# A change to a kernel

A Trainium2 kernel in Tile. Each change is traced through the code before it is run; then its result is given, and at the end why.

## The inputs

From the reference program:

~~~python
D_MODEL = 1024
BATCH = 1
SEQ = 256
DEPTH = 1
HEAD_DIM = 64
N_MOBA_HEADS = 8
N_FOX_HEADS = 8
MOBA_WIDTH = N_MOBA_HEADS * HEAD_DIM
FOX_WIDTH = N_FOX_HEADS * HEAD_DIM
MOBA_BLOCK = 256
MOBA_TOPK = 3
Q_CHUNK = 128
ROPE_THETA = 500000.0
ROPE_DIM = HEAD_DIM // 4
D_FF = 11 * D_MODEL // 4
CONV_WIDTH = 3
NORM_EPS = 1e-6
N_BRANCH = 2
NEG_INF = -1e30
IN_SPLITS = (MOBA_WIDTH, MOBA_WIDTH, MOBA_WIDTH, FOX_WIDTH, FOX_WIDTH, FOX_WIDTH, N_FOX_HEADS, N_BRANCH * D_MODEL)
IN_COLS = sum(IN_SPLITS)
kernel_name = "hybrid_moba_fox_gated_convffn"
_drawn_inputs = setup_inputs
def setup_inputs(seed: int = 0) -> dict:
    key = jax.random.key(seed)
    ks = jax.random.split(key, 18)
    f32 = jnp.float32
    def nrm(k, shape, scale):
        return jax.random.normal(k, shape, f32) * scale
    def gain(k, shape):
        return 1.0 + 0.02 * jax.random.normal(k, shape, f32)
    return {
        "x": nrm(ks[0], (BATCH, SEQ, D_MODEL), 1.0),
        "attn_norm_g": gain(ks[1], (DEPTH, D_MODEL)),
        "w_in": nrm(ks[2], (DEPTH, D_MODEL, IN_COLS), D_MODEL ** -0.5),
        "b_forget": nrm(ks[3], (DEPTH, N_FOX_HEADS), 0.1),
        "b_gate": nrm(ks[4], (DEPTH, N_BRANCH, D_MODEL), 0.1),
        "moba_q_norm_g": gain(ks[5], (DEPTH, HEAD_DIM)),
        "moba_k_norm_g": gain(ks[6], (DEPTH, HEAD_DIM)),
        "fox_q_norm_g": gain(ks[7], (DEPTH, HEAD_DIM)),
        "fox_k_norm_g": gain(ks[8], (DEPTH, HEAD_DIM)),
        "w_branch_moba": nrm(ks[9], (DEPTH, MOBA_WIDTH, D_MODEL), MOBA_WIDTH ** -0.5),
        "w_branch_fox": nrm(ks[10], (DEPTH, FOX_WIDTH, D_MODEL), FOX_WIDTH ** -0.5),
        "w_out": nrm(ks[11], (DEPTH, D_MODEL, D_MODEL), D_MODEL ** -0.5),
        "ffn_norm_g": gain(ks[12], (DEPTH, D_MODEL)),
        "w_ffn_up": nrm(ks[13], (DEPTH, D_MODEL, 2 * D_FF), D_MODEL ** -0.5),
        "ffn_conv_w": nrm(ks[14], (DEPTH, CONV_WIDTH, D_FF), CONV_WIDTH ** -0.5),
        "ffn_conv_b": nrm(ks[15], (DEPTH, D_FF), 0.02),
        "w_ffn_down": nrm(ks[16], (DEPTH, D_FF, D_MODEL), D_FF ** -0.5),
    }
def setup_inputs(seed=0):
    import zlib
    import numpy as np
    out = dict(_drawn_inputs(seed))
    spreads = {}
    factors = {'attn_norm_g': 4.832,
     'b_forget': 3.153,
     'b_gate': 3.687,
     'moba_q_norm_g': 8.0,
     'moba_k_norm_g': 8.0,
     'fox_q_norm_g': 8.0,
     'fox_k_norm_g': 8.0,
     'ffn_norm_g': 4.056,
     'ffn_conv_b': 5.646}
    for name, (base, spread) in spreads.items():
        noise = np.random.default_rng([zlib.crc32(name.encode()), seed]).standard_normal(out[name].shape)
        drawn = base * np.exp(spread * noise) if base else spread * noise
        out[name] = __import__('jax').numpy.asarray(drawn.astype(out[name].dtype))
    for name, factor in factors.items():
        out[name] = (out[name] * factor).astype(out[name].dtype)
    return out
~~~

## The kernel

This version passes the check below.

~~~python
from contextlib import ExitStack
import numpy as np
import concourse.bass as bass
import concourse.tile as tile
from concourse import mybir
from concourse._compat import with_exitstack
F32 = mybir.dt.float32
F32R = mybir.dt.float32r
BF16 = mybir.dt.bfloat16
AF = mybir.ActivationFunctionType
ALU = mybir.AluOpType
AX = mybir.AxisListType
PSUM = bass.MemoryType.PSUM
DRAM = bass.MemoryType.DRAM
P = 128
S = 256
NT = 2
D = 1024
KT = D // P
HD = 64
NH = 8
W4 = 512
DFF = 2816
NF = DFF // P
EPS = 1e-6
BIG = 1e30
HALF = 8
RB, HB, AHEAD = 3, 6, 5
NWARM = 9
SOON = 45
GAPS = (160, 96)
QUARTERS = ((0, 1), (3, 2))
HX = S + 8
HEADW = HX + 2 * W4
C_G2, C_BG, C_CW, C_CB, C_QG, C_BF, C_GR = 0, 8, 24, 90, 112, 116, 124
C_END = 156
@with_exitstack
def decoder_block(ctx, tc, a, out):
    nc = tc.nc
    sb = ctx.enter_context(tc.tile_pool(name="sb", bufs=1))
    ps = ctx.enter_context(tc.tile_pool(name="ps", bufs=1, space=PSUM))
    dr = ctx.enter_context(tc.tile_pool(name="dr", bufs=1, space=DRAM))
    ctx.enter_context(tc.manual_schedule(engines={mybir.EngineType.PE}))
    def T(shape, tag, bufs=1, dt=F32):
        return sb.tile(shape, dt, tag=tag, bufs=bufs, name=tag)
    def flip(a):
        return a.rearrange("p (h c) -> p h c", h=2)[:, ::-1]
    def bank():
        return ps.tile([P, 512], F32, tag="bank", bufs=8, name="bank")
    def gap(tag, n):
        nc.gpsimd.memset(T([P, n // 4], tag), 0.0)
    def T16(n, tag, dt=F32R):
        t = T([P, n * S + 64], tag, 1, dt)
        return t[:, 4:4 + n * S].rearrange("p (k t) -> p k t", k=n)
    gap("gap0", GAPS[0])
    for tag in ("whi", "wlo"):
        T([P, 1088], tag, HB, F32R)
    gap("gap1", GAPS[1])
    for tag in ("xh", "xl", "oh", "ol"):
        T16(KT, tag)
    for tag in ("qT", "kT", "aT"):
        T16(4, tag)
    nc.scalar.preload_act_table_set("natural_log_exp_and_others")
    chunks = [("qkv", m, h) for m in range(4) for h in range(2)]
    chunks += [("wg", c) for c in range(KT)]
    chunks += [("wb", c) for c in range(4)]
    chunks += [("wo", c) for c in range(4)]
    for j in range(NF // 2):
        chunks += [("wu", 2 * j), ("wu", 2 * j + 1)]
        if j > 0:
            chunks.append(("wd", j - 1))
    chunks.append(("wd", NF // 2 - 1))
    units = [(("head", k), 0) for k in range(KT)] + [(c, h) for c in chunks for h in range(2)]
    pos = {u: i for i, u in enumerate(units)}
    split = {}
    loads = {}
    rs_done = []
    state = {"next": 0, "raw": None}
    def after(i, j):
        tc.add_manual_dep(i.ins, j.ins.name, mybir.DependencyInfo(mybir.DependencyClass.NoSync, mybir.DependencyReason.DATA), reason="order")
    def load(upto):
        while state["next"] <= min(upto, len(units) - 1):
            c, h = units[state["next"]]
            if c[0] == "head":
                k = c[1]
                if k < 2:
                    raw = gates[:, 4 * k:4 * k + 4].rearrange("p a b t -> p (a b t)")
                    for s0, s1 in ((0, HX + W4), (HX + W4, HEADW)):
                        loads[c] = nc.sync.dma_start(raw[:, s0:s1], a["head"][k][:, s0:s1])
                    x, g, raw = raw[:, 0:S], raw[:, S:S + 1], raw[:, HX:HEADW]
                    nc.gpsimd.tensor_copy(xT[:, k], x)
                else:
                    if k % 2 == 0:
                        state["raw"] = T([P, 2048], "raw", RB)
                    raw = state["raw"][:, k % 2 * 1024:(k % 2 + 1) * 1024]
                    x, g = xT[:, k], g1[:, k:k + 1]
                    nc.sync.dma_start(x, a["head"][k][:, 0:S])
                    loads[c] = nc.sync.dma_start(raw, a["head"][k][:, HX:HEADW])
                xlo = split_x(k, x, g)
                at, n = 44, 2 if k < 2 else 1
            else:
                at, n = 44 if c[0] == "qkv" else 0, 1
                if h == 0:
                    src = a[c[0]]
                    for j in c[1:]:
                        src = src[j]
                    state["raw"] = T([P, 2048], "raw", RB)
                    loads[c] = nc.sync.dma_start(state["raw"], src)
                raw = state["raw"][:, h * 1024:(h + 1) * 1024]
            hi = T([P, 1088], "whi", HB, F32R)[:, at:at + 1024]
            lo = T([P, 1088], "wlo", HB, F32R)[:, at:at + 1024]
            w = 1024 // n
            for j in range(n):
                s = slice(j * w, (j + 1) * w)
                i = nc.scalar.activation(hi[:, s], raw[:, s], AF.Copy)
                d = nc.vector.tensor_tensor(lo[:, s], raw[:, s], hi[:, s].bitcast(F32), op=ALU.subtract)
                if (c, h) == (("qkv", 0, 1), 0):
                    after(i, rs_done[0])
                    after(d, rs_done[1])
                if c[0] == "head" and j == 0:
                    after(d, xlo)
            if c[0] == "head":
                square_x(k, x, i)
            split[c, h] = (hi, lo)
            state["next"] += 1
    def use(c, h):
        load(min(pos[c, h] + AHEAD, KT + 1) if c[0] == "head" else pos[c, h] + AHEAD)
        return split.pop((c, h))
    gates = T([P, KT, 2, S], "gates")
    sm = T([P, C_END], "sm")
    g1 = T([P, KT], "g1")
    nc.scalar.dma_start(g1, a["g1"])
    def col(c, n=1):
        return sm[:, c:c + n]
    xT = T([P, KT, S], "xT")
    xh = T16(KT, "xh")
    xl = T16(KT, "xl")
    xss = T([P, 2, S], "xss")
    xsq = []
    def split_x(k, x, g):
        if k < 2:
            nc.vector.tensor_scalar_mul(xh[:, k], x, g)
        else:
            nc.scalar.activation(xh[:, k], x, AF.Copy, scale=g)
        return nc.vector.scalar_tensor_tensor(xl[:, k], x, g, xh[:, k].bitcast(F32), op0=ALU.mult, op1=ALU.subtract)
    def square_x(k, x, i):
        sq = T([P, 512], "sq", 2)[:, 0:S]
        after(nc.scalar.activation(sq, x, AF.Square), i)
        if k == 1:
            nc.gpsimd.tensor_tensor(xss[:, 1], xsq[0], sq, op=ALU.add)
        elif k > 1:
            nc.gpsimd.tensor_tensor(xss[:, k % 2], xss[:, (k + 1) % 2], sq, op=ALU.add)
        xsq.append(sq)
    warm = nc.const_aps.tensor(1.0, (P, 512), BF16)
    wp = bank()
    for j in range(NWARM):
        nc.tensor.matmul(wp, warm[:, 0:P], warm, start=True, stop=True)
    load(5)
    ones1 = T([P, 1], "ones1")
    nc.vector.memset(ones1, 1.0)
    cst = T([P, 840], "cst")
    ident = cst[:, 0:128]
    ones = cst[:, 256:384]
    mask3 = cst[:, 384:768]
    cos2 = cst[:, 768:832].rearrange("p (t c) -> p t c", t=NT)
    sel = cst[:, 832:840]
    wfr = T([P, KT, NH], "wfr")
    wfg = T([P, KT, 32], "wfg")
    nc.gpsimd.memset(wfg, 0.0)
    gq = T([P, 2], "gq")
    def tables():
        for t, n in ((sm, "smalls"), (cst, "consts"), (wfr, "wf")):
            after(nc.sync.dma_start(t, a[n]), loads["head", KT - 1])
        nc.gpsimd.memset(sel_wide.bitcast(F32), 0.0)
        nc.gpsimd.tensor_copy(sel_wide[:, 0:NH], sel)
        nc.vector.tensor_scalar_mul(gq, sm[:, C_QG:C_QG + 4:2], -HD ** -0.5)
        nc.vector.tensor_tensor(wfg[:, :, 0:NH], wfr, g1[:, :, None].to_broadcast([P, KT, NH]), op=ALU.mult)
    def rsqrt_mean(dst, ss, n, shape, tag, bufs=2):
        w = T([P, 3] + shape, tag, bufs)
        v, y, t = w[:, 0], w[:, 1], w[:, 2]
        nc.vector.tensor_scalar(v, ss, 1.0 / n, EPS, op0=ALU.mult, op1=ALU.add)
        i = nc.scalar.activation(t, v, AF.Ln), nc.scalar.activation(y, t, AF.Exp, scale=-0.5)
        nc.vector.scalar_tensor_tensor(t, v, -0.5, y, op0=ALU.mult, op1=ALU.mult)
        nc.vector.tensor_tensor(t, t, y, op=ALU.mult)
        d = nc.vector.scalar_tensor_tensor(dst, t, 1.5, y, op0=ALU.add, op1=ALU.mult)
        return i + (d,)
    rsw = T([P, 32], "rsw")
    nc.gpsimd.memset(rsw, 0.0)
    rs = rsw[:, 0:NT]
    rsB = T([P, S], "rsB")
    rope = []
    flat = T16(4, "aT")
    sel_wide = flat[:, 2, 0:P]
    def norm1():
        ssp = bank()
        for t in range(NT):
            nc.tensor.matmul(ssp[:, t:t + 1], xss[:, 1, t * P:(t + 1) * P], ones1, start=True, stop=True)
        rs_done.extend(rsqrt_mean(rs, ssp[:, 0:NT], D, [NT], "rsv")[1:])
        rsT = T([P, 32], "rsT")
        nc.vector.transpose(rsT, rsw)
        rd = dr.tile([NT, P], F32, name="rd")
        for t in range(NT):
            nc.gpsimd.dma_start(rd[t].rearrange("(i p) -> i p", p=32), rsT[t:P:32])
        nc.gpsimd.dma_start(rsB, bass.AP(tensor=rd.tensor, offset=rd.offset, ap=[[0, P], [1, S]]))
        for i in range(2):
            gr = sm[:, C_GR + 16 * i:C_GR + 16 * (i + 1)][:, None, :].to_broadcast([P, NT, 16])
            rc = T([P, NT, 16], f"rc{i}")
            rsn = T([P, NT, 16], f"rsn{i}")
            nc.vector.tensor_tensor(rc, cos2[:, :, 0:16], gr, op=ALU.mult)
            nc.vector.tensor_tensor(rsn, cos2[:, :, 16:32], gr, op=ALU.mult)
            rope.append((rc, rsn))
    V = T([P, NT, 2 * W4], "V")
    def project_qk(k, pts):
        wh, wl = use(("head", k), 0)
        for m, pt in enumerate(pts):
            rh, rl = wh[:, m * W4:(m + 1) * W4], wl[:, m * W4:(m + 1) * W4]
            for i, (lhs, rhs) in enumerate(((xh, rh), (xl, rh), (xh, rl))):
                for t in range(NT):
                    nc.tensor.matmul(pt[t], lhs[:, k, t * P:(t + 1) * P], rhs, start=(k == 0 and i == 0), stop=(k == KT - 1 and i == 2))
    def project(m, pt, h, between=None):
        for hh in range(2):
            if hh and between:
                between()
            wh, wl = use(("qkv", m - 2, h), hh)
            turns = [(k2, i, t) for k2 in range(2) for i in range(3) for t in range(NT)]
            if h == 0 and hh == 0:
                turns.sort(key=lambda x: x[2])
            for k2, i, t in turns:
                k = 4 * h + 2 * hh + k2
                c = slice(k2 * 512, (k2 + 1) * 512)
                lhs, rhs = ((xh, wh), (xl, wh), (xh, wl))[i]
                nc.tensor.matmul(pt[t], lhs[:, k, t * P:(t + 1) * P], rhs[:, c], start=(k == 0 and i == 0), stop=(k == KT - 1 and i == 2))
    def finish_v(pt, m):
        c = slice(m * W4, (m + 1) * W4)
        nc.scalar.activation(V[:, 0, c], pt[0], AF.Copy, scale=rs[:, 0:1])
        for r, q in (halves, halves[::-1]):
            nc.scalar.activation(V[r, 1, c], pt[1][q], AF.Copy, scale=rs[q, 1:2])
    def finish_qk(br, pts):
        n = len(pts)
        ss = T([P, 2, NT, NH], "ss", 2)[:, 0:n]
        for m, (isk, pt) in enumerate(pts):
            for t in range(NT):
                sq = T([P, W4], "sq", 2)
                nc.scalar.activation(sq, pt[t], AF.Square, scale=rs[:, t:t + 1])
                nc.vector.tensor_reduce(ss[:, m, t], sq.rearrange("p (h d) -> p h d", h=NH), axis=AX.X, op=ALU.add)
        f = T([P, 2, NT, NH], "qf", 2)[:, 0:n]
        rsqrt_mean(f.rearrange("p m t h -> p (m t h)"), ss.rearrange("p m t h -> p (m t h)"), HD, [n * NT * NH], "qfv")
        nc.vector.tensor_tensor(f, f, rs[:, None, :, None].to_broadcast([P, n, NT, NH]), op=ALU.mult)
        qns = []
        for m, (isk, pt) in enumerate(pts):
            qn = T([P, NT, NH, HD], "qn", 2)
            qns.append(qn)
            for t in range(NT):
                nc.vector.tensor_tensor(qn[:, t], pt[t].rearrange("p (h d) -> p h d", h=NH),
                                        f[:, m, t, :, None].to_broadcast([P, NH, HD]), op=ALU.mult)
            if br == 0:
                rc, rsn = rope[isk]
                p1 = T([P, NT, NH, 16], "p1", 1)
                p2 = T([P, NT, NH, 16], "p2", 1)
                x16 = qn[:, :, :, 0:16]
                nc.vector.tensor_tensor(p1, x16, rc[:, :, None, :].to_broadcast([P, NT, NH, 16]), op=ALU.mult)
                nc.vector.tensor_tensor(p2, x16, rsn[:, :, None, :].to_broadcast([P, NT, NH, 16]), op=ALU.mult)
                nc.vector.tensor_tensor(qn[:, :, :, 0:8], p1[:, :, :, 0:8], p2[:, :, :, 8:16], op=ALU.add)
                nc.vector.tensor_tensor(qn[:, :, :, 8:16], p1[:, :, :, 8:16], p2[:, :, :, 0:8], op=ALU.add)
        return qns
    qT = T16(4, "qT", F32)
    kT = T16(4, "kT", F32)
    halves = (slice(0, HD), slice(HD, P))
    def turn_qk(qn, br, isk):
        g = col(C_QG + 2 * br + 1) if isk else gq[:, br:br + 1]
        tp = banks()
        for t in range(NT):
            for b in range(4):
                for h, r in enumerate(halves):
                    src = qn[r, t, 2 * b:2 * b + 2].rearrange("p h d -> p (h d)")
                    nc.tensor.transpose(tp[h][:, (4 * t + b) * HD:(4 * t + b + 1) * HD], src, ident[r, r])
        dst = (kT if isk else qT).rearrange("p b (m c) -> p m b c", m=4)
        places = (slice(2, 0, -1), slice(3, None, -3)) if isk else (slice(0, 4, 2), slice(1, 4, 2))
        for h in range(2):
            src = tp[h].rearrange("p (t b c) -> p t b c", t=NT, b=4)
            nc.scalar.activation(dst[:, places[h]], src, AF.Copy, scale=g)
    bias = T([P, NH, 384], "bias")
    cc = T([P, NT, NH], "cc")
    cW = T([32, S], "cW")
    nc.gpsimd.memset(cW, 0.0)
    cT = cW[0:NH]
    cU = T([32, S], "cU")
    fg = {}
    def forget_a():
        fp = bank()
        for k in range(KT):
            r = slice(32 * (k % 4), 32 * (k % 4 + 1))
            nc.tensor.matmul(fp[r, :S], wfg[:, k], xT[:, k], start=(k < 4), stop=(k >= 4))
        nc.scalar.activation(flat[:, 0], fp[:, :S], AF.Copy)
        nc.vector.tensor_tensor(flat[:, 1], fp[:, :S], flat[:, 0].bitcast(F32), op=ALU.subtract)
    def row(i):
        return gates[:NH, i // 2, i % 2]
    def forget_b():
        ft = bank()[:, 0:S]
        for i in range(2):
            nc.tensor.matmul(ft, sel_wide, flat[:, i], start=(i == 0), stop=(i == 1))
        nc.vector.tensor_tensor(row(1), ft[:NH], rsB[:NH], op=ALU.mult)
    def forget_chain(done):
        bf = col(C_BF)[:NH]
        z, az, e, u, l, d, r = (row(i) for i in range(1, 8))
        nc.scalar.activation(az, z, AF.Abs, bias=bf)
        nc.scalar.activation(e, az, AF.Exp, scale=-1.0)
        nc.vector.tensor_scalar_add(u, e, 1.0)
        nc.scalar.activation(l, u, AF.Ln)
        nc.scalar.activation(r, l, AF.Exp, scale=-1.0)
        nc.vector.scalar_tensor_tensor(d, u, -1.0, e, op0=ALU.add, op1=ALU.subtract)
        nc.gpsimd.tensor_tensor(d, d, r, op=ALU.mult)
        nc.gpsimd.tensor_tensor(l, l, d, op=ALU.subtract)
        nc.vector.tensor_scalar(z, z, bf, 0.0, op0=ALU.add, op1=ALU.min)
        nc.gpsimd.tensor_tensor(z, z, l, op=ALU.subtract)
        scan = nc.vector.tensor_tensor_scan(cT, nc.const_aps.tensor(1.0, (NH, S), F32), z, 0.0, ALU.mult, ALU.add)
        after(scan, done)
        cd = dr.tile([NH, S], F32, name="cd")
        nc.gpsimd.dma_start(cd, cT)
        cB = gates[:, 4:].rearrange("p a b t -> p (a b) t")
        nc.gpsimd.dma_start(cB, bass.AP(tensor=cd.tensor, offset=cd.offset, ap=[[0, P], [S, NH], [1, S]]))
        fg.update(cB=cB)
        nc.vector.transpose(cU, cW)
        turned = cU.rearrange("p (i h) -> p i h", h=32)
        for i in range(4):
            step = 6 if i < 2 else 2
            nc.gpsimd.tensor_copy(cc[32 * i:32 * (i + 1)], turned[:, i:i + step + 1:step, 0:NH])
    def forget_bias(done):
        for j, (kb, t) in enumerate([(0, 0), (1, 1), (0, 1)]):
            dst = bias[:, :, j * P:(j + 1) * P]
            src = fg["cB"][:, :, kb * P:(kb + 1) * P]
            if kb:
                d4, src = (v.rearrange("p n (h c) -> p n h c", h=2) for v in (dst, src))
                i = nc.vector.tensor_tensor(d4, src[:, :, ::-1], cc[:, t, :, None, None].to_broadcast([P, NH, 2, HD]), op=ALU.subtract)
                after(i, done)
            else:
                i = nc.vector.tensor_tensor(dst, src, cc[:, t, :, None].to_broadcast([P, NH, P]), op=ALU.subtract)
                after(i, done)
            if j != 2:
                nc.vector.tensor_tensor(dst, dst, mask3[:, None, j * P:(j + 1) * P].to_broadcast([P, NH, P]), op=ALU.add)
    oh = T16(KT, "oh")
    ol = T16(KT, "ol")
    probs = {}
    last_exp = []
    def scores(br):
        sps = [banks() for _ in range(3)]
        at = [((0, 0), (0, P)), ((0, 3 * P), (1, 0)), ((2, 0), (1, S)), ((2, P), (2, S))]
        def piece(n, t, j):
            b, o = at[n][t]
            return sps[b][j][:, o:o + (t + 1) * P]
        for n, pair in enumerate(range(4)):
            for t in range(NT):
                for c, q in enumerate(QUARTERS[t]):
                    seen, unseen = (slice(0, (q + 1) * HD), slice((q + 1) * HD, P)) if t == 0 else (slice((3 - q) * HD, S), slice(0, (3 - q) * HD))
                    keys = slice(seen.start + (1 - t) * P, seen.stop + (1 - t) * P)
                    for j, r in enumerate(halves):
                        nc.tensor.matmul(piece(n, t, j)[halves[c], seen], qT[r, pair, q * HD:(q + 1) * HD], kT[r, pair, keys], start=True, stop=True)
                    if q % 2 == 0:
                        for j, r in enumerate(halves):
                            nc.tensor.matmul(piece(n, t, j)[halves[c], unseen], warm[r, 0:HD], warm[r, 0:HD], start=True, stop=True)
        return [[[piece(n, t, j) for t in range(NT)] for j in range(2)] for n in range(4)]
    def softmax(br, pair, sps):
        s = T([P, 2, 384], "s", 4)
        nm = T([P, 2, 2], "nm", 4)
        l = T([P, 2, 2], "l", 4)
        for j in range(2):
            h = 2 * pair + j
            sp = sps[j]
            for i, c in enumerate((slice(0, 128), slice(128, 384))):
                nc.vector.tensor_tensor_reduce(s[:, j, c], sp[i], mask3[:, c] if br == 0 else bias[:, h, c],
                                               scale=1.0, scalar=3e38, op0=ALU.add, op1=ALU.min, accum_out=nm[:, j, i:i + 1])
            for i, c in enumerate((slice(0, 128), slice(128, 384))):
                last_exp[:] = [nc.scalar.activation(s[:, j, c], s[:, j, c], AF.Exp, scale=-1.0, bias=nm[:, j, i:i + 1], accum_out=l[:, j, i:i + 1])]
        r = T([P, 2, 2], "r", 4)
        nc.vector.reciprocal(r, l)
        for j in range(2):
            for i, c in enumerate((slice(0, 128), slice(128, 384))):
                n = nc.vector.tensor_scalar_mul(s[:, j, c], s[:, j, c], r[:, j, i:i + 1])
        probs[br, pair] = s
        return n
    def turn(br):
        pT = T([P, 4, 2, 384], "pT")
        tps = [banks() for _ in range(3)]
        for g in range(24):
            pair, j, b = g // 6, g // 3 % 2, g % 3
            s = probs[br, pair]
            for h, r in enumerate(halves):
                nc.tensor.transpose(tps[g // 8][h][:, g % 8 * HD:(g % 8 + 1) * HD], s[r, j, b * P:(b + 1) * P], ident[r, r])
        dst = pT.rearrange("p q j (b h c) -> p h (q j b) c", b=3, h=2)
        for i in range(3):
            for h in range(2):
                nc.scalar.activation(dst[:, h, 8 * i:8 * i + 8], tps[i][h].rearrange("p (g c) -> p g c", g=8), AF.Copy)
        for pair in range(4):
            probs[br, pair] = pT[:, pair]
    def values(br):
        ops = banks()
        o4 = [o.rearrange("p (h b t) -> p h b t", h=2, b=4) for o in ops]
        def product(o, r, k, b, c, pair, j, start, stop):
            vc = br * W4 + (2 * pair + j) * HD
            p = probs[br, pair][:, j, b * P:(b + 1) * P]
            p = flip(p) if b else p.rearrange("p (h c) -> p h c", h=2)
            nc.tensor.matmul(o, V[r, k, vc:vc + HD], p[r, c], start=start, stop=stop)
        one, two, both, full = slice(0, 1), slice(1, 2), slice(0, 2), slice(0, P)
        for i, k, b, c in ((0, 0, 0, two), (1, 0, 2, both), (1, 1, 1, two)):
            for pair in range(4):
                for j, m in enumerate(halves):
                    product(o4[i][m, c, pair], full, k, b, c, pair, j, b != 1 and pair == 0, False)
        for pair in range(4):
            for j, m in enumerate(halves):
                product(o4[0][m, 0, pair], halves[0], 0, 0, one, pair, j, False, pair == 3)
                product(o4[1][m, 0, pair], halves[1], 1, 1, one, pair, j, False, pair == 3)
        b = slice(4 * br, 4 * br + 4)
        for i in range(2):
            h, l = (v[:, b, i * P:(i + 1) * P].rearrange("p b (h t) -> p h b t", h=2) for v in (oh, ol))
            nc.scalar.activation(h, o4[i], AF.Copy)
            nc.vector.tensor_tensor(l, o4[i], h.bitcast(F32), op=ALU.subtract)
    def twin(kind, c, dst, mh, ml, late=False, between=None):
        for h in range(2):
            wh, wl = use((kind, c), h)
            turns = [(i, k4) for k4 in range(4) for i in range(2)] if late and h else [(i, k4) for i in range(2) for k4 in range(4)]
            for i, k4 in turns:
                o = dst[:, i * S:(i + 1) * S]
                k = 4 * h + k4
                w = slice(k4 * 256 + i * P, k4 * 256 + (i + 1) * P)
                nc.tensor.matmul(o, wh[:, w], mh[:, k], start=(k == 0 and i == 0), stop=False)
                nc.tensor.matmul(o, wh[:, w], ml[:, k], start=False, stop=False)
                nc.tensor.matmul(o, wl[:, w], mh[:, k], start=False, stop=(k == KT - 1 and i == 1))
                if h and between and (i, k4) == turns[0]:
                    between()
    def gate(c):
        gp = bank()
        twin("wg", c, gp, xh, xl)
        nc.vector.tensor_tensor(gates[:, c], gp.rearrange("p (b t) -> p b t", b=2), rsB[:, None, :].to_broadcast([P, 2, S]), op=ALU.mult)
    def gate_sigmoid(c):
        for br in range(2):
            i = nc.scalar.activation(gates[:, c, br], gates[:, c, br], AF.Sigmoid, bias=col(C_BG + br * KT + c))
            after(i, last_exp[0])
        return i
    def soon():
        return tc.high_priority(offset=SOON)
    def banks():
        return [bank() for _ in range(NT)]
    pq, pk, pv = banks(), banks(), banks()
    for k in range(KT):
        project_qk(k, (pq, pk))
        if k == 2:
            tables()
    with soon():
        norm1()
        qn, kn = finish_qk(0, ((0, pq), (1, pk)))
    project(2, pv, 0)
    project(2, pv, 1)
    finish_v(pv, 0)
    pq, pk = banks(), banks()
    project(3, pq, 0)
    project(3, pq, 1)
    with soon():
        forget_a()
    turn_qk(qn, 0, 0)
    turn_qk(kn, 0, 1)
    with soon():
        qn, = finish_qk(1, ((0, pq),))
    def between():
        with soon():
            forget_b()
    project(4, pk, 0, between)
    with soon():
        sps = scores(0)
        for pair in range(2):
            done = softmax(0, pair, sps[pair])
    forget_chain(done)
    project(4, pk, 1)
    with soon():
        kn, = finish_qk(1, ((1, pk),))
    for pair in range(2, 4):
        done = softmax(0, pair, sps[pair])
    pv = banks()
    project(5, pv, 0)
    project(5, pv, 1)
    finish_v(pv, 1)
    gate(0)
    with soon():
        forget_bias(done)
    turn(0)
    gate(1)
    values(0)
    turn_qk(qn, 1, 0)
    turn_qk(kn, 1, 1)
    gate(2)
    with soon():
        for pair, sp in enumerate(scores(1)):
            softmax(1, pair, sp)
    gate(3)
    gate(4)
    gate(5)
    gate(6)
    turn(1)
    gate(7)
    values(1)
    sig = [gate_sigmoid(c) for c in range(KT)]
    tables = [nc.scalar.preload_act_table_set("natural_log_exp_and_others")]
    for i in sig:
        after(tables[0], i)
    mh = T16(KT, "xh")
    ml = T16(KT, "xl")
    for c in range(4):
        bp = banks()
        for br in range(2):
            wh, wl = use(("wb", c), br)
            for j in range(2):
                o = bp[j][:, br * S:(br + 1) * S]
                for k in range(4):
                    w = slice(k * 256 + j * P, k * 256 + (j + 1) * P)
                    nc.tensor.matmul(o, wh[:, w], oh[:, 4 * br + k], start=(k == 0), stop=False)
                    nc.tensor.matmul(o, wh[:, w], ol[:, 4 * br + k], start=False, stop=False)
                    nc.tensor.matmul(o, wl[:, w], oh[:, 4 * br + k], start=False, stop=(k == 3))
        for j in range(2):
            b = 2 * c + j
            m2 = T([P, 2, S], "sq", 2)
            nc.vector.tensor_tensor(m2, bp[j].rearrange("p (b t) -> p b t", b=2), gates[:, b], op=ALU.mult)
            nc.vector.tensor_tensor(m2[:, 0], m2[:, 0], m2[:, 1], op=ALU.add)
            nc.scalar.activation(mh[:, b], m2[:, 0], AF.Copy)
            nc.vector.tensor_tensor(ml[:, b], m2[:, 0], mh[:, b].bitcast(F32), op=ALU.subtract)
    hh = T16(KT, "oh")
    hl = T16(KT, "ol")
    acc = [bank() for _ in range(4)]
    x1 = xT
    sqs = T([P, S], "sqs")
    for c in range(4):
        for h in range(2):
            wh, wl = use(("wo", c), h)
            j = 2 * (c % 2) + h
            for i in range(2):
                o = acc[j][:, i * S:(i + 1) * S]
                for k4 in range(4):
                    k = 4 * (c // 2) + k4
                    w = slice(k4 * 256 + i * P, k4 * 256 + (i + 1) * P)
                    nc.tensor.matmul(o, wh[:, w], mh[:, k], start=(k == 0 and i == 0), stop=False)
                    nc.tensor.matmul(o, wh[:, w], ml[:, k], start=False, stop=False)
                    nc.tensor.matmul(o, wl[:, w], mh[:, k], start=False, stop=(k == KT - 1 and i == 1))
            if c >= 2:
                xx = x1[:, 2 * j:2 * j + 2]
                nc.vector.tensor_tensor(xx, acc[j].rearrange("p (b t) -> p b t", b=2), xx, op=ALU.add)
                for b in (2 * j, 2 * j + 1):
                    g = col(C_G2 + b)
                    nc.scalar.activation(hh[:, b], x1[:, b], AF.Copy, scale=g)
                    nc.vector.scalar_tensor_tensor(hl[:, b], x1[:, b], g, hh[:, b].bitcast(F32), op0=ALU.mult, op1=ALU.subtract)
                sq = T([P, 2, S], "sq", 2)
                nc.scalar.activation(sq, xx, AF.Square)
                if j == 0:
                    nc.gpsimd.tensor_tensor(sqs, sq[:, 0], sq[:, 1], op=ALU.add)
                else:
                    nc.gpsimd.tensor_tensor(sqs, sqs, sq[:, 0], op=ALU.add)
                    nc.gpsimd.tensor_tensor(sqs, sqs, sq[:, 1], op=ALU.add)
    sqr = T([P, NH, 384], "bias", 1, F32R)
    sqh, sql, ones_r = sqr[:, 0, 0:S], sqr[:, 1, 0:S], sqr[:, 2, 0:P]
    nc.gpsimd.tensor_copy(ones_r, ones)
    nc.scalar.activation(sqh, sqs, AF.Copy)
    nc.gpsimd.tensor_tensor(sql, sqs, sqh.bitcast(F32), op=ALU.subtract)
    sp = bank()
    rs2 = T([P, S], "rs2")
    acts = {}
    def up(f):
        up_ = bank()
        twin("wu", f, up_, hh, hl, f == 0, norm2 if f == 1 else None)
        return up_
    def norm2():
        nc.tensor.matmul(sp[:, 0:S], ones_r, sqh, start=True, stop=False)
        nc.tensor.matmul(sp[:, 0:S], ones_r, sql, start=False, stop=True)
        i = rsqrt_mean(rs2, sp[:, 0:S], D, [S], "s", 4)
        after(i[0], tables[0])
        tables.append(nc.scalar.preload_act_table_set("silu_and_others"))
        after(tables[1], i[1])
    def finish_up(f, up_):
        ev = T([P, 2, S], "sq", 2)
        nc.vector.tensor_tensor(ev, up_.rearrange("p (b t) -> p b t", b=2), rs2[:, None, :].to_broadcast([P, 2, S]), op=ALU.mult)
        u, g = ev[:, 0], ev[:, 1]
        w = T([P, 3, S], "s", 4)
        cv, sl, av = w[:, 0], w[:, 1], w[:, 2]
        nc.scalar.activation(cv, g, AF.Identity, scale=col(C_CW + 2 * NF + f), bias=col(C_CB + f))
        nc.vector.scalar_tensor_tensor(cv[:, 1:], g[:, 0:S - 1], col(C_CW + NF + f), cv[:, 1:], op0=ALU.mult, op1=ALU.add)
        nc.vector.scalar_tensor_tensor(cv[:, 2:], g[:, 0:S - 2], col(C_CW + f), cv[:, 2:], op0=ALU.mult, op1=ALU.add)
        i = nc.scalar.activation(sl, cv, AF.Silu)
        if f < 2:
            after(i, tables[1])
        nc.vector.tensor_tensor(av, u, sl, op=ALU.mult)
        if f % 2 == 0:
            acts[f // 2] = T16(4, ("qT", "kT", "aT")[f // 2 % 3])
        ah, al = acts[f // 2][:, f % 2], acts[f // 2][:, 2 + f % 2]
        nc.scalar.activation(ah, av, AF.Copy)
        nc.vector.tensor_tensor(al, av, ah.bitcast(F32), op=ALU.subtract)
    acc = [bank() for _ in range(5)]
    yy = T([P, KT, S], "gates")
    def down(p):
        ac = acts.pop(p)
        last = p == NF // 2 - 1
        w2 = [use(("wd", p), h) for h in range(2)]
        order = [(h, d) for d in ((0, 1), (2, 3), (4, 5), (6,), (7,)) for h in range(2)] if last else [(h, (d,)) for h in range(2) for d in range(KT)]
        for h, ds in order:
            wh, wl = w2[h]
            ah, al = ac[:, h], ac[:, 2 + h]
            for d in ds:
                b = 4 if d == 7 else d // 2
                c = d % 2 if d < 6 else 0
                o = acc[b][:, c * S:(c + 1) * S]
                w = slice(d * P, (d + 1) * P)
                nc.tensor.matmul(o, wh[:, w], ah, start=(p == 0 and h == 0 and c == 0), stop=False)
                nc.tensor.matmul(o, wh[:, w], al, start=False, stop=False)
                nc.tensor.matmul(o, wl[:, w], ah, start=False, stop=(last and h == 1 and d == ds[-1]))
            if last and h == 1:
                n = len(ds)
                y = yy[:, ds[0]:ds[0] + n]
                nc.vector.tensor_tensor(y, acc[b][:, 0:n * S].rearrange("p (b t) -> p b t", b=n), x1[:, ds[0]:ds[0] + n], op=ALU.add)
                nc.sync.dma_start(out[:, ds[0]:ds[0] + n], y)
    for j in range(NF // 2):
        u = up(2 * j)
        if j > 0:
            finish_up(2 * j, u)
        v = up(2 * j + 1)
        if j == 0:
            finish_up(0, u)
        finish_up(2 * j + 1, v)
        if j > 0:
            down(j - 1)
    down(NF // 2 - 1)
def _layout(i):
    f = np.float32
    x = i["x"][0]
    w = i["w_in"][0]
    k128 = lambda m: m.reshape(-1, P, m.shape[1]).transpose(1, 0, 2)
    c = np.ascontiguousarray
    a = {}
    qkv = w[:, :6 * W4].reshape(2, 4, P, 6, W4)
    a["qkv"] = c(qkv[:, :, :, 2:].transpose(3, 0, 2, 1, 4).reshape(4, 2, P, 2048))
    a["head"] = c(np.concatenate([x.T.reshape(KT, P, S), np.tile(i["attn_norm_g"][0].reshape(KT, P, 1), (1, 1, 8)), qkv[:, :, :, 0:2].reshape(KT, P, 2 * W4)], 2))
    a["wf"] = c(k128(w[:, 6 * W4:6 * W4 + NH]))
    wg = w[:, 6 * W4 + NH:].reshape(KT, P, 2, KT, P)
    a["wg"] = c(wg.transpose(3, 1, 0, 2, 4).reshape(KT, P, 2048))
    wb = np.concatenate([i["w_branch_moba"][0], i["w_branch_fox"][0]]).reshape(KT, P, 4, 256)
    a["wb"] = c(wb.transpose(2, 1, 0, 3).reshape(4, P, 2048))
    wo = i["w_out"][0].reshape(2, 4, P, 2, 2, 256)
    a["wo"] = c(wo.transpose(0, 3, 2, 4, 1, 5).reshape(4, P, 2048))
    wu = i["w_ffn_up"][0].reshape(KT, P, 2, NF, P)
    a["wu"] = c(wu.transpose(3, 1, 0, 2, 4).reshape(NF, P, 2048))
    a["wd"] = c(i["w_ffn_down"][0].reshape(NF // 2, 2, P, D).transpose(0, 2, 1, 3).reshape(NF // 2, P, 2048))
    sm = np.empty((P, C_END), f)
    a["g1"] = c(i["attn_norm_g"][0].reshape(KT, P).T)
    sm[:, C_G2:C_G2 + 8] = i["ffn_norm_g"][0].reshape(KT, P).T
    sm[:, C_BG:C_BG + 16] = i["b_gate"][0].reshape(2 * KT, P).T
    sm[:, C_CW:C_CW + 66] = i["ffn_conv_w"][0].reshape(3 * NF, P).T
    sm[:, C_CB:C_CB + 22] = i["ffn_conv_b"][0].reshape(NF, P).T
    gm = ["moba_q_norm_g", "moba_k_norm_g", "fox_q_norm_g", "fox_k_norm_g"]
    for j, n in enumerate(gm):
        sm[0:64, C_QG + j] = sm[64:128, C_QG + j] = i[n][0]
        if j < 2:
            sm[0:16, C_QG + j] = sm[64:80, C_QG + j] = 1.0
            sm[:, C_GR + 16 * j:C_GR + 16 * (j + 1)] = i[n][0][None, 0:16]
    sm[:, C_BF:C_BF + 8] = 0.0
    sm[0:8, C_BF] = i["b_forget"][0]
    a["smalls"] = sm
    cs = np.zeros((P, 840), f)
    cs[:, 0:128] = np.eye(P)
    tri = np.tril(np.ones((P, P), f))
    cs[:, 128:256] = tri.T
    cs[:, 256:384] = 1.0
    mask = np.where(tri > 0, f(0), f(BIG))
    cs[:, 384:512] = mask
    cs[:, 512:640] = np.roll(mask, (64, 64), (0, 1))
    inv = np.power(f(500000.0), -np.arange(HALF, dtype=f) * f(2.0) / f(16)).astype(f)
    ang = np.arange(S, dtype=f)[:, None] * inv[None]
    co, si = np.cos(ang), np.sin(ang)
    tab = np.concatenate([co, co, si, -si], 1).reshape(NT, P, 32).transpose(1, 0, 2)
    cs[:, 768:832] = tab.reshape(P, 64)
    cs[np.arange(P) % 32 < NH, 832 + np.arange(P)[np.arange(P) % 32 < NH] % 32] = 1.0
    a["consts"] = cs
    return a
def kernel(**inputs):
    import concourse.bacc as bacc
    from concourse.bass_utils import run_bass_kernel_spmd
    inputs = {k: np.asarray(v) for k, v in inputs.items()}
    arrays = _layout(inputs)
    nc = bacc.Bacc("TRN2", target_bir_lowering=False, num_devices=1, dynamic_dma_scratch_size=4096)
    args = {n: nc.dram_tensor("in_" + n, v.shape, mybir.dt.from_np(v.dtype), kind="ExternalInput").ap() for n, v in arrays.items()}
    out = nc.dram_tensor("out_0", (P, KT, S), F32, kind="ExternalOutput").ap()
    with tile.TileContext(nc) as tc:
        decoder_block(tc, args, out)
    r = run_bass_kernel_spmd(nc, [{"in_" + n: v for n, v in arrays.items()}], core_ids=[0])
    return np.ascontiguousarray(r.results[0]["out_0"].transpose(2, 1, 0)).reshape(1, S, D)
~~~

## The check

Each version is built for the chip and then run in the instruction-level simulator with its race detector on. The run must end, and the outputs must be finite and agree with the reference within bounds. A version can fail by a data race, a semaphore race, a deadlock, NaN or inf, wrong values, a read of memory that it has not written, or a refusal by the build. The simulator fills memory that was never written with NaN and refuses most reads of bytes that still belong to an earlier tile. Tile gives a tile its slot at its first write; tiles of one tag take their slots in the order in which the code first writes them, while other ready work may be reordered; a deadlock over slots is found when the kernel is built.

## Change 1, to the kernel above

~~~diff
--- before.py
+++ after.py
@@ -355,9 +355,6 @@
                     keys = slice(seen.start + (1 - t) * P, seen.stop + (1 - t) * P)
                     for j, r in enumerate(halves):
                         nc.tensor.matmul(piece(n, t, j)[halves[c], seen], qT[r, pair, q * HD:(q + 1) * HD], kT[r, pair, keys], start=True, stop=True)
-                    if q % 2 == 0:
-                        for j, r in enumerate(halves):
-                            nc.tensor.matmul(piece(n, t, j)[halves[c], unseen], warm[r, 0:HD], warm[r, 0:HD], start=True, stop=True)
         return [[[piece(n, t, j) for t in range(NT)] for j in range(2)] for n in range(4)]
     def softmax(br, pair, sps):
         s = T([P, 2, 384], "s", 4)
~~~

### Trace

1. The diff has one hunk, in `scores(br)`. It deletes `if q % 2 == 0:` and its two matmuls (`j` = 0, 1), which wrote `warm[r, 0:HD]` products into `piece(n, t, j)[halves[c], unseen]`. This touches the six PSUM tiles of tag "bank" that `scores` takes (three pairs from `banks()`). `unseen` is still computed but now unused. No shape, tag, slot count or DMA changes.

2. Which regions did the deleted lines write? `QUARTERS = ((0, 1), (3, 2))`.
 - t=0, c=0, q=0: rows 0:64, `seen` = 0:64, `unseen` = 64:128. The fill ran.
 - t=0, c=1, q=1: rows 64:128, `seen` = 0:128, `unseen` = 128:128, empty. No fill.
 - t=1, c=0, q=3: rows 0:64, `seen` = 0:256, `unseen` = 0:0. No fill.
 - t=1, c=1, q=2: rows 64:128, `seen` = 64:256, `unseen` = 0:64. The fill ran.
 The surviving matmul therefore leaves two 64x64 corners per head: rows 0:64, columns 64:128 of the t=0 piece, and rows 64:128, columns 0:64 of the t=1 piece.

3. Does another piece write those corners? From `at`, which holds (bank pair, column offset):
 - n=0: t=0 is pair 0, columns 0:128; t=1 is pair 0, columns 128:384.
 - n=1: t=0 is pair 0, 384:512; t=1 is pair 1, 0:256.
 - n=2: t=0 is pair 2, 0:128; t=1 is pair 1, 256:512.
 - n=3: t=0 is pair 2, 128:256; t=1 is pair 2, 256:512.
 The pieces are disjoint, and j picks separate banks, so no neighbour covers them. For n=0, j=0 the corner at bank columns 64:128, rows 0:64 has no writer in this tile. In the last trip, n=3, t=1, the corner is bank columns 256:320, rows 64:128, again without a writer.

4. Could a surviving matmul touch the corners as a side effect? Each output is `[halves[c], seen]`: 64 rows, two full quadrants, with no rounding beyond them. `start=True` clears `has_written` bits over the bank and quadrants, but the Trainium skill's PSUM page states that this clears bits and leaves the data alone. Nothing in the group accumulates later, so dropping the fills does not upset any sum. The corners are simply not written.

5. Are the corners read? `softmax` runs `nc.vector.tensor_tensor_reduce(s[:, j, c], sp[i], mask3[:, c] if br == 0 else bias[:, h, c], ...)`. `sp[0]` is the whole piece, 128 rows by 128 columns, and `sp[1]` is 128 rows by 256 columns. Neither operand is cut to `seen`. The very first call, pair 0, j=0, i=0, reads rows 0:64, columns 64:128 of its bank.

6. Does the mask save the read? The mask adds 1e30 at unseen places, and `op1=ALU.min` then ignores them; `exp` gives 0 there. With finite leftovers the numbers would come out right. But the add consumes the PSUM operand first, so the mask is applied after the read and does not avoid it.

7. What lies in those bytes? The tag has `bufs=8`. First writes before `scores(0)`: `wp` 1, first `pq`, `pk`, `pv` 6, `ssp` 1, second `pq` and `pk` (the latter by `project(4, pk, 0, between)`) 4, `fp` 1, two `turn_qk` calls 4, `ft` 1. That makes 18, so the six score tiles are numbers 19 to 24 and all land in reused slots. The corners still hold an earlier tile's bytes, which the simulator refuses to read; where no earlier tile had written those bytes, they would be never-written memory. Both are the same class.

8. Remaining places: ordering. The deleted matmuls were on the tensor engine and carried no hand-written wait. The reduce still depends on the surviving matmuls of the bank, so no race appears. Slot releases still follow the softmax reads, so no new cycle over slots arises. `warm` remains used by the NWARM loop. `scores(1)` has the same gap, later.

9. Weighing: one fault, certain on every schedule, since no instruction writes the corners. It is met at the first `tensor_tensor_reduce` of `softmax(0, 0, ...)`. Wrong values or NaN could only follow once that read were allowed. The forecast is a refused read of bytes that the current score tile never wrote.

Verdict before the run: it reads memory that it has not written, or goes out of bounds (chance of passing: 3 in 100).

### Result

The version read memory that it had not written, or went out of bounds.

~~~text
RuntimeError: Attempt to read data for psum tensor bank_664 (id: 19) accessed memory that's potentially conflicting with
  - bank_568 (line 49, id: 15)
~~~

## Trying a fix

Steps 3, 5 and 7 found it. `bank_664` (id 19) matches their nineteenth tile, the first score tile; `bank_568` (line 49, id 15) is an earlier tenant of tag "bank". The repair must write both corners without fills, so the surviving matmuls take every key; `scores(1)` is covered too.

~~~diff
--- before.py
+++ after.py
@@ -352,5 +352,5 @@
             for t in range(NT):
                 for c, q in enumerate(QUARTERS[t]):
-                    seen, unseen = (slice(0, (q + 1) * HD), slice((q + 1) * HD, P)) if t == 0 else (slice((3 - q) * HD, S), slice(0, (3 - q) * HD))
+                    seen = slice(0, (t + 1) * P)
                     keys = slice(seen.start + (1 - t) * P, seen.stop + (1 - t) * P)
                     for j, r in enumerate(halves):
~~~

Each piece is now written in full: columns 0:128 at t=0 from keys 128:256, columns 0:256 at t=1 from keys 0:256. `turn_qk` fills all of `kT`. The corners hold finite scores, and `mask3` or `bias` adds 1e30 exactly there, so the minimum and the exponentials are unchanged. Banks, slots and instruction count stay as in the failing version. The remaining risk is a changed schedule, which is small. Chance of passing: 95 in 100.

The patched version passed the check.

The run confirms that whole-row products close the refused read in both `scores` calls; the patched version was not run on a chip. The patch cures the fault: the fill instructions stay deleted, but the tensor engine again writes the corners, with products that the reduce reads and the mask then takes out of the result. Equating id 19 with the nineteenth tile is likely, not shown. "exactly there" is false: the 1e30 also covers the unseen half of each diagonal 64x64 block. No other place needs mending.

## Why change 1 failed

The deciding rule is the stated check: most reads of bytes that still belong to an earlier tile are refused, that of a `tensor_tensor_reduce` among them, whatever is done with them afterwards. Before the change, the two deleted `warm` matmuls gave every corner a finite value of its own tile, so the whole-piece reads were legal.

By the code, a chip would likely be unharmed by finite leftovers, since the masked places drop out of the minimum and of the `Exp`. A leftover NaN or inf could do harm, and the Trainium skill's PSUM page says that data persists between kernels. None of this was run.

The trace in hindsight. The forecast was right. Steps 2, 5 and 7 decided it. Recounting gives the same 18 earlier "bank" tiles (1+6+1+4+1+4+1), so the six score tiles are numbers 19 to 24 in the order of first writes. The piece offsets of step 3 and the finite-leftover argument of step 6 also hold. The result settles the doubt in step 7 between an old tile's bytes and never-written memory: it was an old tile's. That the first `tensor_tensor_reduce` raised it remains likely, as the message names no instruction.

To carry over. When writes that look like dummy filler are removed from a reused PSUM tile, compare the union of the remaining writes with the full extent of each later read; a mask added during the read does not make unwritten bytes legal for the checker.
